# A change to a kernel

A Trainium2 kernel in raw Bass. Each change is traced through the code before it is run; then its result is given, and at the end why.

## The inputs

From the reference program:

~~~python
D_MODEL = 1024
BATCH = 1
SEQ = 256
DEPTH = 1
HGRN_EXPAND = 128
HGRN_WIDTH = D_MODEL
HGRN_HEADS = HGRN_WIDTH // HGRN_EXPAND
HGRN_HEAD_V = HGRN_WIDTH // HGRN_HEADS
HGRN_CHUNK = 16
POOL_WINDOWS = (2, 4, 8, 16)
POOL_GROUPS = len(POOL_WINDOWS)
POOL_WIDTH = D_MODEL
POOL_GROUP_DIM = POOL_WIDTH // POOL_GROUPS
D_FF = 4 * D_MODEL
IN_COLS = 4 * HGRN_WIDTH + POOL_WIDTH + 2 * D_MODEL
DEEPNORM_ALPHA = (2.0 * DEPTH) ** 0.25
DEEPNORM_BETA = (8.0 * DEPTH) ** -0.25
LN_EPS = 1e-5
RMS_EPS = 1e-6
N_MEM = 256
EPS = 1e-6
NEG = -1e30
ROPE_THETA = 10000.0
MOBA_HEADS = 8
MOBA_HD = 64
MOBA_WIDTH = MOBA_HEADS * MOBA_HD
MOBA_BLOCK = 256
MOBA_TOPK = 3
Q_CHUNK = 128
GMLP_GROUPS = 8
GMLP_GD = 64
GMLP_WIDTH = GMLP_GROUPS * GMLP_GD
GMLP_CHUNK = 128
N_BRANCH = 2
IN_COLS_2 = 3 * MOBA_WIDTH + 2 * GMLP_WIDTH + N_BRANCH * D_MODEL
XA_HEADS = 4
XA_HD = 128
XA_WIDTH = XA_HEADS * XA_HD
PEER_HEADS = 8
PEER_NKEYS = 128
PEER_N = PEER_NKEYS * PEER_NKEYS
PEER_DQ = 256
def setup_inputs(seed=0):
    out = dict(first_inputs(seed))
    for name, value in second_inputs(seed + 1).items():
        if name != "x":
            out[name + "_2"] = value
    return out
def setup_inputs(seed=0):
    import zlib
    import numpy as np
    out = dict(_drawn_inputs(seed))
    spreads = {}
    factors = {'lb_logits': 3.216,
     'hgrn_norm_g': 3.805,
     'norm_mix_g_2': 4.353,
     'gmlp_norm_g_2': 6.915,
     'norm_xa_g_2': 8.0,
     'norm_mem_g_2': 8.0,
     'norm_ffn_g_2': 27.84,
     'final_g_2': 31.91}
    for name, (base, spread) in spreads.items():
        noise = np.random.default_rng([zlib.crc32(name.encode()), seed]).standard_normal(out[name].shape)
        drawn = base * np.exp(spread * noise) if base else spread * noise
        out[name] = __import__('jax').numpy.asarray(drawn.astype(out[name].dtype))
    for name, factor in factors.items():
        out[name] = (out[name] * factor).astype(out[name].dtype)
    return out
~~~

## The kernel

This version passes the check below. Parts that the changes do not touch are left out, as marked.

~~~python
from contextlib import ExitStack
import numpy as np
import concourse.bass as bass
import concourse.mybir as mybir
P = 128
T = 256
MT = T // P
D = 1024
DC = D // P
HEADS = 8
CH = 16
NCH = T // CH
# ... lines 13 to 16 left out
XH, XHD = 4, 128
# ... lines 18 to 27 left out
AX = mybir.AxisListType.X
STAGES = [
    ("f", 4, 4), ("q", 4, 4), ("i", 4, 0), ("pv", 4, 4), ("og", 4, 4), ("ga", 4, 4), ("gb", 4, 4),
    ("pool", 1, 4), ("wa", 4, 4), ("wo", 4, 0), ("xka", 1, 1), ("up", 16, 16), ("down", 16, 0),
    ("xv", 2, 2), ("xkb", 1, 1), ("q2", 2, 2), ("k2", 2, 2), ("v2", 2, 2), ("gu", 2, 2), ("gv", 2, 2),
# ... lines 33 to 38 stand in the diff
    BLOCK[_n], RING[_n], GROUPS[_n] = _b, _r, (_nb, _ng)
    _b, _r = _b + _nb, _r + _ng
NBLOCKS = _b
WIDE, WBLOCKS = {}, {}
_w = 0
for _n, _k in [("i", 2), ("wo", 2), ("down", 8), ("wo2", 2), ("xo", 1)]:
    WIDE[_n], WBLOCKS[_n] = _w, _k
    _w += 4
def half_end(b, h=1):
    return 2 * b + h + 1
def group_end(stage, j):
    nb, ng = GROUPS[stage]
    if ng < nb:
        return half_end(BLOCK[stage] + (nb // ng) * (j + 1) - 1)
    per = ng // nb
    return half_end(BLOCK[stage] + j // per, 1 if per == 1 else (j % per) * 2 // per)
# ... lines 55 to 66 left out
VEC = {n: 8 * i for i, n in enumerate(
# ... lines 68 to 80 left out
class Steps:
    def __init__(self, eng, sem):
        self.eng, self.sem, self.n, self.dyn = eng, sem, 0, 0
        self.met = None
    def do(self, ins):
        ins.then_inc(self.sem, 1)
        self.n += 1
    def sync(self):
        self.wait(self.sem, self.dyn + self.n)
    def wait(self, sem, value):
        if self.met and not isinstance(value, int):
            value = self.eng.to_reg(value)
            self.eng.wait_ge(*self.met)
        self.eng.wait_ge(sem, value)
# ... lines 95 to 113 left out
def build(nc, weights, vecs, consts, xT, x, mem, rows, gws, gbs, subkeys, experts, out):
    ctx = ExitStack()
    with ctx:
# ... lines 117 to 126 left out
        def unit(name, u, shape, dt=F32, off=0):
            size = int(np.prod(shape[1:])) * 4
            o = BASE + SMALL + u * UB + off
            assert o + size <= BASE + SMALL + 24 * UB
            return nc.alloc_sbuf_tensor_at(name, shape, dt, offset=o)
        def sem(name):
            return ctx.enter_context(nc.semaphore(name))
# ... lines 134 to 145 left out
        opA, opB = pair("opA", 8, DC), pair("opB", 10, DC)
        both_C = unit("both_C", 12, [P, 2, DC, T], F32R)
        opC = both_C[:, 0, :, :], both_C[:, 1, :, :]
        XF = unit("XF", 14, [P, DC, T])
        Q = unit("Q", 14, [P, HEADS, T])
        FK = unit("FK", 15, [P, HEADS, T])
        KE = unit("KE", 16, [P, HEADS, T])
        G = unit("G", 17, [P, HEADS, T])
        EG = unit("EG", 18, [P, HEADS, T])
        KI = unit("KI", 19, [P, HEADS, T])
        VN = unit("VN", 10, [P, MT, HEADS, P])
        K2 = unit("K2", 15, [P, HEADS, T // QUAD, PAIR])
        K3 = unit("K3", 15, [P, HEADS, MT, QUAD], off=4096)
        KB = unit("KB", 17, [P, HEADS, P], off=4096)
        KN = unit("KN", 17, [P, HEADS, P])
        Q2 = unit("Q2", 18, [P, HEADS, T // QUAD, PAIR])
        Q3 = unit("Q3", 18, [P, HEADS, MT, QUAD], off=4096)
# ... lines 163 to 169 stand in the diff
        GA = unit("GA", 19, [P, DC, T])
        GB = unit("GB", 16, [P, DC, T])
        SQ = unit("SQ", 20, [P, MT, HEADS, P])
        ON = unit("ON", 17, [P, MT, HEADS, P])
        MB = unit("MB", 14, [P, DC, T])
        AM = unit("AM", 18, [P, 4, 2, T])
        MEM = unit("MEM", 21, [P, MT, D])
        XR = unit("XR", 23, [P, MT, D])
        LNR = unit("LNR", 22, [P, 2, D])
# ... lines 179 to 184 left out
        VX = unit("VX", 8, [P, MT, XH * XHD], off=4096)
        XN = unit("XN", 21, [P, MT, D])
# ... lines 187 to 190 left out
        V2 = unit("V2", 17, [P, MT, 512])
        GU = unit("GU", 17, [P, 4, T], off=4096)
        GV = unit("GV", 18, [P, MT, 512])
# ... lines 194 to 270 left out
        psum = ctx.enter_context(nc.psum_tensor("ps", [P, 8, 512], F32))
        def bank(r):
            return psum[:, r % 2, :]
# ... lines 274 to 293 left out
        def wait_query(eng, j, m):
            if m:
                eng.wait_ge(gemm_done, half_end(PQ0 + j))
            else:
                eng.wait_ge(half_done, 5 + j)
# ... lines 299 to 302 left out
        first_in, gemm_done = sem("first_in"), sem("gemm_done")
# ... lines 304 to 312 left out
        dve_step, act_step, pool_step = sem("dve_step"), sem("act_step"), sem("pool_step")
# ... lines 314 to 317 left out
        o_done, sq_done, o_var, o_std = sem("o_done"), sem("sq_done"), sem("o_var"), sem("o_std")
        on_ready, o_ready, pooled_ready, m_ready = (
            sem("on_ready"), sem("o_ready"), sem("pooled_ready"), sem("m_ready"))
# ... lines 321 to 337 left out
        pq_in = {j: sem(f"pq_in{j}") for j in PQW}
        dot_done, gelu_done, coef_ready, dg_ready, up_done = (
            sem("dot_done"), sem("gelu_done"), sem("coef_ready"), sem("dg_ready"), sem("up_done"))
        fin_x, fin_sq, fin_ms, fin_sd, fin_r, fin_y, fin_z, stored = (
# ... lines 342 to 348 stand in the diff
        def wait_drained(eng, stage, j):
            r = RING[stage] + j
            eng.wait_ge(drained[r % 2], r // 2 + 2)
        def wide(eng, stage, n):
            eng.wait_ge(gemm_done, half_end(BLOCK[stage] + WBLOCKS[stage] * (n // 2 + 1) - 1))
            return psum[:, 4 + n, :]
        def wait_wide(eng, stage, n):
            eng.wait_ge(wide_drained, WIDE[stage] + n)
        def wait_stage(eng, stage, n):
            for j in range(max(0, n - 2), n):
                wait_drained(eng, stage, j)
        def has_hi(eng, name, j):
            eng.wait_ge(split_hi, SPLIT[name] + j + 1)
        def has_lo(eng, name, j):
            eng.wait_ge(split_lo, SPLIT[name] + j + 1)
        def two(op, j):
            return op[0][:, 2 * j:2 * j + 2, :], op[1][:, 2 * j:2 * j + 2, :]
        def batch(eng, name, j=0):
            a = AUX[name] + j
            eng.wait_ge(aux_done, a + 1)
            return aux_bank(name, j)
        def drain_aux(ins, name, j=0):
            ins.then_inc(aux_drained[(AUX[name] + j) % 2], 1)
        def wait_aux(eng, name, j=0):
            a = AUX[name] + j
            eng.wait_ge(aux_drained[a % 2], a // 2 + 1)
# ... lines 375 to 387 left out
        def wait_row(eng, it, k):
            if not isinstance(it, int):
                n = LOOPED[0] * TOPK + k
                eng.wait_ge(row_in[UNIT_OF[n]], (it - LOOPED[0]) * 16 + 16 * NTH[n])
                return R[UNIT_OF[n]]
            n = it * TOPK + k
            eng.wait_ge(row_in[UNIT_OF[n]], 16 * NTH[n])
# ... lines 395 to 399 left out
        def _(sp):
            def load_x(h):
                sp.dma_start(XF[:, 4 * h:4 * h + 4, :], xT[:, 4 * h:4 * h + 4, :]).then_inc(x_in[h], 16)
            def load(b, s, after=None):
                if after is not None:
                    sp.wait_ge(gemm_done, after)
# ... lines 406 to 446 left out
        def _(pe):
            def take(s, ready):
                pe.wait_ge(lo_ready, ready)
                return w_hi[s], w_lo[s]
            def free_bank(r):
                pe.wait_ge(drained[r % 2], r // 2 + 1)
            def parts(w, op):
                return ((w[0], op[1]), (w[1], op[0]), (w[0], op[0]))
            def across(dst, w, op, ks, first=True, last=True, k0=0):
                for c in range(2):
                    for i in ks:
                        for n, (a, b) in enumerate(parts(w, op)):
                            mm = pe.matmul(dst[:, c * T:(c + 1) * T], a[:, i, c * P:(c + 1) * P],
# ... lines 460 to 462 left out
                                           skip_group_check=True)
                return mm
            def down(dst, w, op, ks, first=True, last=True, k0=0):
                for m in range(MT):
                    for i in ks:
                        for n, (a, b) in enumerate(parts(w, op)):
                            mm = pe.matmul(dst[:, m * 256:(m + 1) * 256],
# ... lines 470 to 472 left out
                                           skip_group_check=True)
                return mm
            def halves_of(kind, dst, s, op, ready, need=None, first=True, last=True, k0=0, mid=None):
                for h in range(2):
                    if mid and h == 1:
                        mid()
                    w = take(s, ready + h)
                    if need:
                        has_lo(pe, *need[h])
                    kind(dst, w, op, range(4 * h, 4 * h + 4), first and h == 0, last and h == 1, k0
                         ).then_inc(gemm_done, 1)
            def one(stage, j, op, kind, need=None, mid=None):
# ... lines 485 to 490 stand in the diff
                w = raw[b % 4] if j < 2 else PQW[j]
                for h in hs:
                    if h == 0:
                        free_bank(r)
# ... lines 495 to 497 left out
                    for c in range(2):
                        for k in range(4 * h, 4 * h + 4):
                            mm = pe.matmul(bank(r)[:, c * P:(c + 1) * P], w[:, k, c * P:(c + 1) * P],
                                           H4[:, k, m * P:(m + 1) * P], start=(c == 0 and k == 0),
                                           stop=(k == 7), skip_group_check=True)
                    if m:
                        mm.then_inc(gemm_done, 1)
# ... lines 505 to 516 left out
            def wide_groups(stage, op, name=None, mid=None):
                for g in range(2):
                    if mid and g == 1:
                        mid()
                    for k in range(WBLOCKS[stage]):
                        b = BLOCK[stage] + WBLOCKS[stage] * g + k
                        for h in range(2):
# ... lines 524 to 526 left out
                            for m in range(MT):
                                for i in (2 * h, 2 * h + 1):
                                    for n, (a, o) in enumerate(parts(w, op)):
                                        mm = pe.matmul(
# ... lines 531 to 534 left out
                                            skip_group_check=True)
# ... lines 536 to 538 left out
                            mm.then_inc(gemm_done, 1)
            def first_of(name):
                return ((name, 1), (name, 3))
            def halves(stage, j, op, kind, need=None):
                b = BLOCK[stage] + j
                for h in range(2):
# ... lines 545 to 549 left out
                    kind(bank(r), w, op, range(4 * h, 4 * h + 4), k0=-4 * h).then_inc(gemm_done, 1)
# ... lines 551 to 570 left out
            for p in range(4):
# ... lines 572 to 577 left out
                if p % 2:
                    mm.then_inc(gemm_done, 1)
# ... lines 580 to 601 left out
            def cross(n):
                m, q = n // 2, n % 2
                dst = free_aux(*cross_batch(n))
                for h in range(4):
                    hh, t = 4 * q + h, slice(m * P, (m + 1) * P)
                    pe.matmul(dst[:, h * P:(h + 1) * P], KE[:, hh, t], Q[:, hh, t], start=True, stop=True)
                    for k in range(2):
                        pe.matmul(dst[QUAD * k:QUAD * k + PAIR,
                                      h * P + QUAD * k + PAIR:h * P + QUAD * (k + 1)],
                                  K2[:, hh, 2 * m + k, :], Q2[:, hh, 2 * m + k, :], start=True, stop=True,
                                  skip_group_check=True)
# ... lines 613 to 623 left out
            def outputs(m):
# ... lines 625 to 628 left out
                for h in range(HEADS):
                    dst = psum[:, 4 + 2 * m + h // 4, (h % 4) * P:(h % 4 + 1) * P]
                    mm = pe.matmul(dst, PT[:, m, h, :], VN[:, m, h, :], start=(h % 4 == 0), stop=True,
                                   skip_group_check=True)
                if m:
                    for h in range(HEADS):
                        dst = psum[:, 6 + h // 4, (h % 4) * P:(h % 4 + 1) * P]
                        mm = pe.matmul(dst, QB[:, h, :], S[:, h, :], start=False, stop=True,
                                       skip_group_check=True)
                mm.then_inc(o_done, 1)
            def outputs_turn(j):
                if j == 0:
                    pe.wait_ge(on_ready, 1)
                to_across("oT", ON_, j)
            ON_ = ON[:, :, :, :].rearrange("p m h d -> p m (h d)")
            one("pv", 0, opA, across)
            one("pv", 1, opA, across)
            scores(0)
            scores(1)
            one("pv", 2, opA, across)
            scores(2)
            scores(3)
# ... lines 651 to 666 stand in the diff
                one("ga", j, opA, across)
            outputs_turn(0)
            outputs_turn(1)
            one("ga", 3, opA, across)
            outputs_turn(2)
            outputs_turn(3)
            for j in range(4):
                one("gb", j, opA, across)
            def pool_groups(h):
                b = BLOCK["pool"]
                w = take(b % 4, half_end(b, h))
                for g in (2 * h, 2 * h + 1):
                    has_lo(pe, "pooled", g)
                    r = RING["pool"] + g
                    free_bank(r)
                    mm = across(bank(r), w, opB, range(2 * g, 2 * g + 2))
                mm.then_inc(gemm_done, 1)
            pool_groups(0)
            pool_groups(1)
            one("wa", 0, opC, across, first_of("o"))
# ... lines 687 to 705 left out
            def up_block(s, ready, need=None):
                dst = up_banks(s)
                for h in range(2):
                    w_up, w_down = take((b0 + s) % 4, ready + h)
                    if need:
                        has_lo(pe, *need[h])
                    for c in range(2):
                        for k in range(4 * h, 4 * h + 4):
                            pe.matmul(dst[:, c, :], w_up[:, k, c * P:(c + 1) * P], both_C[:, :, k, :],
                                      start=(k == 0), stop=False, skip_group_check=True)
                            mm = pe.matmul(dst[:, c, 0:T], w_down[:, k, c * P:(c + 1) * P], both_C[:, 0, k, :],
                                           start=False, stop=(k == 7), skip_group_check=True)
                    mm.then_inc(gemm_done, 1)
            for s in range(4):
                free_bank(r0 + s)
                up_block(s, half_end(b0 + s, 0), first_of("ln1") if s == 0 else None)
            with pe.Fori(1, 4) as i:
                for s in range(4):
                    pe.wait_ge(drained[(r0 + s) % 2], i * 2 + ((r0 + s) // 2 + 1))
                    up_block(s, i * 8 + half_end(b0 + s, 0))
# ... lines 726 to 732 stand in the diff
                    to_across("h2T", XN, j)
            one("xkb", 0, opB, across, mid=turn_mixed)
            one("q2", 0, opC, across, first_of("h2"))
            one("q2", 1, opC, across)
# ... lines 737 to 743 stand in the diff
                else:
                    pe.wait_ge(quad_read, 2)
                for part in range(2):
                    for h in range(4):
                        rw = slice(32 * h, 32 * h + 32)
                        dst = psum[:, 4 + h, :]
                        mm = pe.matmul(dst[:, 0:P], QR[rw, a, part, 0:P], KR[rw, a, part, 0:P],
                                       start=(part == 0), stop=(part == 1), skip_group_check=True)
                        mm = pe.matmul(dst[:, P:3 * P], QR[rw, a, part, P:T], KR[rw, a, part, :],
                                       start=False, stop=(part == 1), skip_group_check=True)
                mm.then_inc(quad_done, 1)
            def att_turn(a):
                pe.wait_ge(att_p, a + 1)
                for h in range(4):
                    for n in range(3):
                        mm = pe.transpose(psum[:, 4 + h, n * P:(n + 1) * P],
                                          AS[:, h, n * P:(n + 1) * P], ident)
                mm.then_inc(quad_done, 1)
            def att_values(a):
                pe.wait_ge(att_t, a + 1)
                if a == 0:
                    wait_stage(pe, "v2", 2)
                dst = free_aux(f"pv{a}")
                for h in range(4):
# ... lines 768 to 770 left out
                    pe.matmul(o, V2[:, 0, vs], ATT[:, h, 0:T], start=True, stop=False,
                              skip_group_check=True)
                    mm = pe.matmul(o[:, P:T], V2[:, 1, vs], ATT[:, h, T:3 * P], start=False,
                                   stop=True, skip_group_check=True)
                mm.then_inc(aux_done, 1)
            def spatial(n):
                dst = free_aux("z", n)
                for c in range(2):
                    for m in range(MT):
                        for half in range(2):
                            g = 2 * (2 * n + c) + half
                            mm = pe.matmul(dst[64 * half:64 * half + 64,
                                               (c * MT + m) * P:(c * MT + m + 1) * P],
                                           GV[:, m, g * 64:(g + 1) * 64], WS[:, g, :],
                                           start=True, stop=True, skip_group_check=True)
                mm.then_inc(aux_done, 1)
            att_scores(0)
# ... lines 788 to 796 stand in the diff
            att_turn(1)
            one("ga2", 2, opC, across)
            att_values(1)
            one("ga2", 3, opC, across)
            one("gb2", 0, opC, across)
            one("gb2", 1, opC, across)
# ... lines 803 to 806 left out
            one("gb2", 2, opC, across)
            one("gb2", 3, opC, across)
            for j in range(2):
                halves("ma", j, AT, across, "at")
            for j in range(2):
                halves("gm", j, GM, across, "gm")
            def side_half(stage, op, g, m, k, h):
                nk = WBLOCKS[stage]
                b = BLOCK[stage] + nk * g + k
                w = take(b % 4, half_end(b, h))
                for i in (2 * h, 2 * h + 1):
                    for n, (a, o) in enumerate(parts(w, op)):
                        mm = pe.matmul(psum[:, 4 + 2 * m + g, :], o[:, 4 * k + i, m * P:(m + 1) * P],
# ... lines 820 to 822 left out
                                       skip_group_check=True)
                if m:
                    mm.then_inc(gemm_done, 1)
# ... lines 826 to 831 left out
            def both_sides(stage, op, name):
                nk = WBLOCKS[stage]
                for k in range(nk):
                    b = BLOCK[stage] + k
                    for h in range(2):
                        w = take(b % 4, half_end(b, h))
                        has_lo(pe, name, 2 * k + h)
                        for m in range(MT):
                            for i in (2 * h, 2 * h + 1):
                                for n, (a, o) in enumerate(parts(w, op)):
                                    mm = pe.matmul(psum[:, 4 + 2 * m, :], o[:, 4 * k + i, m * P:(m + 1) * P],
# ... lines 843 to 845 left out
                                                   skip_group_check=True)
                        mm.then_inc(gemm_done, 1)
# ... lines 848 to 854 left out
            def cross_query(m, pieces):
                r = RING["xq"] + m
                for k, h in pieces:
# ... lines 858 to 868 left out
                    if m:
                        mm.then_inc(gemm_done, 1)
# ... lines 871 to 890 left out
            def cross_values(m):
                wait_stage(pe, "xv", 2)
# ... lines 893 to 945 left out
            def sums(it, g):
                m = it // 8
                pe.wait_ge(dg_ready, 8 * it + g + 1)
                for k in range(*PICKS[it][g]):
                    rows_ = wait_row(pe, it, k)
                    for n in range(2):
                        mm = pe.matmul(psum[:, 4 + 2 * m + n, :], DIAG[:, k, :],
                                       rows_[:, D + n * 512:D + (n + 1) * 512],
                                       start=(it % 8 == 0 and k == 0), stop=True,
                                       skip_group_check=True)
# ... lines 956 to 994 left out
        def _(act):
            st = Steps(act, act_step)
            def upper(s, in_at, halves_=(0, 1)):
                for h in halves_:
                    act.wait_ge(raw_ready[s], in_at)
                    act.activation(w_hi[s][:, 4 * h:4 * h + 4, :], raw[s][:, 4 * h:4 * h + 4, :],
                                   ACT.Copy).then_inc(hi_ready, 1)
# ... lines 1002 to 1005 left out
            for h in range(2):
                ks = slice(4 * h, 4 * h + 4)
                act.wait_ge(x_in[h], 16)
                act.activation(opA[0][:, ks, :], XF[:, ks, :], ACT.Copy).then_inc(split_hi, 1)
# ... lines 1010 to 1013 left out
            act.activation(w_hi[1][:, 0:4, :], raw[1][:, 0:4, :], ACT.Copy).then_inc(hi_ready, 1)
            upper(1, 16, halves_=(1,))
            split_to = [1]
            def ahead(b):
                while split_to[0] < min(b, BLOCK["pq"] - 1):
                    split_to[0] += 1
                    upper(split_to[0] % 4, 16 * (split_to[0] // 4 + 1))
            def upper_half(b, h):
                split_to[0] = b
                upper(b % 4, 16 * (b // 4 + 1), halves_=(h,))
            def evac(stage, j, dst, func, further=True):
                pb = group(act, stage, j)
# ... lines 1026 to 1031 stand in the diff
                pa = batch(act, name, j)
                if gain is None:
                    return act.activation(two(op, j)[0], v3(pa, 2), ACT.Copy).then_inc(split_hi, 1)
                for c in (2 * j, 2 * j + 1):
                    g = vec[:, VEC[gain] + c:VEC[gain] + c + 1]
                    src = pa[:, (c % 2) * T:(c % 2 + 1) * T]
                    ins = act.activation(op[0][:, c, :], src, ACT.Copy, scale=g)
                    if c % 2 == 0:
                        st.do(ins)
                ins.then_inc(split_hi, 1)
            act.wait_ge(lb_diff, 1)
            act.activation(lbd[:, :], lbd[:, :], ACT.Exp).then_inc(lb_exp, 1)
            ahead(2)
            for j in range(4):
                evac("f", j, FK[:, 2 * j:2 * j + 2, :], ACT.Sigmoid)
            act.wait_ge(f_ready, 1)
            act.activation(KE[:, :, :], FK[:, :, :], ACT.Ln).then_inc(logf_ready, 1)
            for j in range(2):
                evac("q", j, Q[:, 2 * j:2 * j + 2, :], ACT.Silu)
# ... lines 1051 to 1053 left out
            for j in range(2, 4):
                evac("q", j, Q[:, 2 * j:2 * j + 2, :], ACT.Silu)
            act.wait_ge(kd_ready, 1)
            act.activation(KE[:, :, :], KE[:, :, :], ACT.Exp).then_inc(ke_exp, 1)
            ahead(14)
            for j in range(4):
                evac("pv", j, PV[:, 2 * j:2 * j + 2, :], ACT.Copy, further=j < 3)
            for q in range(2):
                drain_aux(act.activation(KN[:, 4 * q:4 * q + 4, :], v3(batch(act, "kT", q), 4), ACT.Copy),
# ... lines 1063 to 1069 stand in the diff
                               psum[:, 4 + 2 * m:6 + 2 * m, :].rearrange("p a b -> p (a b)"), ACT.Square
                               ).then_inc(sq_done, 1)
            act.dma_start(MEM[:, :, :], mem.rearrange("(m p) d -> p m d", p=P)).then_inc(mem_in, 16)
            for j in range(4):
                evac("ga", j, GA[:, 2 * j:2 * j + 2, :], ACT.Sigmoid)
# ... lines 1075 to 1090 stand in the diff
            act.wait_ge(mem_in, 16)
            for m in range(MT):
                st.do(act.activation(SQ[:, m].rearrange("p h t -> p (h t)"),
                                     MEM[:, m, :], ACT.Square, accum_out=msq[:, m:m + 1]))
            ahead(31)
            st.sync()
            act.activation(mrs[:, :], msq[:, :], ACT.Copy).then_inc(mem_sq, 1)
# ... lines 1098 to 1100 left out
            for j in range(4):
                ahead(31 + j)
                act.wait_ge(m_ready, j + 1)
                hi_of(j, AM[:, j], opA)
            for j in range(4):
                hi_turned("memT", j, opB, "memg")
                ahead(35 + min(j, 1))
            ahead(BLOCK["wo"] + 5)
# ... lines 1109 to 1118 left out
            with act.Fori(0, 4) as i:
                for s in range(4):
                    act.wait_ge(gemm_done, i * 8 + half_end(b0 + s))
                    act.activation(US[:, s % 2], up_banks(s)[:, :, 0:T], ACT.Copy).then_inc(up_copied, 1)
# ... lines 1123 to 1133 left out
            ahead(BLOCK["down"] + 4)
            act.wait_ge(x_res, 2)
            act.dma_start(LNR[:, :, :], rows[2:4, :].partition_broadcast(P)).then_inc(rows_in, 16)
            ahead(BLOCK["xkb"])
# ... lines 1138 to 1144 left out
            def scaled(n):
                act.wait_ge(rms_rst, n)
                act.activation(XN[:, 1, :], XR[:, 1, :], ACT.Copy, scale=rst[:, 1:2]).then_inc(rms_z, 1)
            act.wait_ge(gemm_done, half_end(BLOCK["down"] + 15))
            act.dma_start(GR[:, :], rows[4:5, 0:512].rearrange("a n -> (a n)").partition_broadcast(P)
                          ).then_inc(gml_in, 16)
            act.dma_start(WS[:, :, :], gws).then_inc(gml_in, 16)
# ... lines 1152 to 1158 stand in the diff
                if m == 0:
                    st.do(ins)
# ... lines 1161 to 1167 stand in the diff
                if j == 1:
                    ahead(BLOCK["q2"] + 1)
            evac("xkb", 0, KX[:, 2:4, :], ACT.Copy, further=False)
# ... lines 1171 to 1177 stand in the diff
                    for m in range(MT):
                        sl = slice(0, P) if m == 0 else slice(P, 3 * P)
                        ins = act.activation(AS[:, h, sl], AS[:, h, sl], ACT.Exp,
                                             bias=amx[:, 2 * h + m:2 * h + m + 1],
# ... lines 1182 to 1185 left out
            def turned(a, n, src, dst):
                act.wait_ge(quad_done, n)
                act.activation(dst, src, ACT.Copy).then_inc(att_t, 1)
            warm(ACT.Exp)
            exps(0)
            for j in range(2):
# ... lines 1192 to 1198 stand in the diff
            for m in range(MT):
                ins = act.activation(ZB[:, 0].rearrange("p a b c -> p (a b c)"), GV[:, m, :],
                                     ACT.Square, accum_out=ssq[:, m, 1:2])
                if m == 0:
# ... lines 1203 to 1206 left out
            for j in range(2):
                evac("ga2", j, GA2[:, 2 * j:2 * j + 2, :], ACT.Sigmoid)
            turned(1, 4, psum[:, 4:8, 0:384], ATT[:, :, :])
            for j in range(2, 4):
                evac("ga2", j, GA2[:, 2 * j:2 * j + 2, :], ACT.Sigmoid)
            hi_of(1, v3(batch(act, "pv1"), 2), AT)
            for j in range(4):
                evac("gb2", j, GB2[:, 2 * j:2 * j + 2, :], ACT.Sigmoid)
                if j == 1:
                    for n in range(2):
                        act.wait_ge(gm_ready, n + 1)
                        hi_of(n, ZB[:, n].rearrange("p c m t -> p c (m t)"), GM)
            ahead(BLOCK["gm"] + 1)
            for j in range(4):
# ... lines 1221 to 1224 left out
                else:
                    act.wait_ge(gemm_done, half_end(BLOCK["ma"] + 1))
                    act.dma_start(LNR[:, :, :], rows[5:7, :].partition_broadcast(P)).then_inc(rows2_in, 16)
            ahead(BLOCK["wo2"] + 3)
            act.wait_ge(gemm_done, half_end(BLOCK["gm"] + 1))
# ... lines 1230 to 1243 left out
            def hi_side(m, q):
                act.activation(opB[0][:, 4 * q:4 * q + 4, m * P:(m + 1) * P],
                               v3(batch(act, *norm_turn(m, q)), 4), ACT.Copy).then_inc(split_hi, 1)
            def cross_rows(m):
                if m:
                    act.wait_ge(gemm_done, half_end(xq + 1))
# ... lines 1250 to 1252 left out
                drain(act.activation(QN[:, m, :], bank(RING["xq"] + m), ACT.Copy, scale=rst[:, m:m + 1]),
                      "xq", m)
            def cross_across(m):
                name = ("qTa", "qTb")[m]
                drain_aux(act.activation(QX[:, :, m * P:(m + 1) * P], v3(batch(act, name), 4), ACT.Copy), name)
# ... lines 1258 to 1267 left out
            def cross_turned(m, n):
                act.wait_ge(quad_done, 7 + 4 * m + n)
                act.activation(XT[:, 2 * n:2 * n + 2, :, m * P:(m + 1) * P],
                               psum[:, 4 + 2 * m + n, :].rearrange("p (h s t) -> p h s t", h=2, s=2),
                               ACT.Copy).then_inc(xt_second if n else att_t, 1)
            def values_hi(m):
                act.activation(AXo[0][:, :, m * P:(m + 1) * P], v3(batch(act, ("xpva", "xpvb")[m]), 4),
                               ACT.Copy).then_inc(split_hi, 1)
            def rows_across(name, m):
                drain_aux(act.activation(H4[:, 0:4, m * P:(m + 1) * P], v3(batch(act, name, 0), 4),
# ... lines 1278 to 1315 left out
            def head_scores(j, m):
                name = scores_of(j, m)
                act.wait_ge(xn_r, 3 + m)
                drain_aux(act.activation(SC[:, m, 2 * j:2 * j + 2, :], v3(batch(act, *name)[:, 0:T], 2),
# ... lines 1320 to 1343 left out
            def queries(j, m):
                drain(act.activation(QP[:, :, m * P:(m + 1) * P], v3(wait_query(act, j, m), 2), ACT.Copy),
                      "pq", QUERIES.index((j, m)))
            queries(0, 0)
            drain_aux(act.activation(SC[:, 0, 0:2, :], v3(batch(act, *scores_of(0, 0))[:, 0:T], 2), ACT.Copy),
# ... lines 1349 to 1384 left out
            for it in range(1, 15):
                one_, two_ = pass_queries(it)
                late_ = pass_queries(it - 1)[1] if it > 1 else (0, 1)
                for g in range(8):
# ... lines 1389 to 1401 left out
                    if it == 14 and g == 0:
                        act.wait_ge(fin_x, 1)
                        square(0, 0, slice(0, D)).then_inc(fin_sq, 1)
# ... lines 1405 to 1410 left out
            square(1, 1, slice(512, D)).then_inc(fin_sq, 1)
            last_root(1)
            act.wait_ge(fin_r, 2)
            act.activation(YO[:, 1, 512:D], XN[:, 1, 512:D], ACT.Copy, scale=rst[:, 1:2]).then_inc(fin_z, 1)
            act.wait_ge(fin_z, 1)
            act.dma_start(out[P:2 * P, 512:D], YO[:, 1, 512:D]).then_inc(stored, 16)
        @block.vector
        def _(dve):
            st = Steps(dve, dve_step)
            for s in range(2):
                dve.engine_nop().then_inc(drained[s], 1)
# ... lines 1422 to 1429 left out
            def lo_of(j, src, op, name):
                lower(j, src, op, name).then_inc(split_lo, 1)
            def lo_drained(name, batch_, jb):
                wait_aux(dve, batch_, jb)
                dve.engine_nop().then_inc(split_lo, 1)
            def lo_turned(name, batch_, j, op, gain=None):
                pa = batch(dve, batch_, j)
                if gain is None:
                    ins = lower(j, v3(pa, 2), op, name)
                else:
                    has_hi(dve, name, j)
                    for c in (2 * j, 2 * j + 1):
                        ins = dve.scalar_tensor_tensor(
                            out=op[1][:, c, :], in0=pa[:, (c % 2) * T:(c % 2 + 1) * T],
                            scalar=V(gain, c), in1=op[0][:, c, :], op0=ALU.mult, op1=ALU.subtract)
                        if c % 2 == 0:
                            st.do(ins)
                drain_aux(ins, batch_, j)
                lo_drained(name, batch_, j)
# ... lines 1449 to 1475 left out
            V = lambda n, c: vec[:, VEC[n] + c:VEC[n] + c + 1]
# ... lines 1477 to 1550 left out
            def levels_near():
# ... lines 1552 to 1560 left out
                dve.engine_nop().then_inc(levels_ready, 1)
# ... lines 1562 to 1584 left out
            def masked(batch_, m, q, mask):
                pa = batch(dve, *batch_)
# ... lines 1587 to 1590 left out
                drain_aux(ins, *batch_)
# ... lines 1592 to 1624 left out
            for q in range(2):
                drain_aux(dve.tensor_copy(S[:, 4 * q:4 * q + 4, :], v3(batch(dve, "state", q), 4)), "state", q)
# ... lines 1627 to 1629 left out
            for q in range(2):
                masked(("sx23", q), 1, q, xm)
            st.then(dve.tensor_tensor(sumB[:, 4:6, o:], sumA[:, 6:8, o:], sumA[:, 6:8, o - 8:o + T - 8],
                                      ALU.add))
            ahead_low(21)
            for g in range(4):
                pooled(g)
            ahead_low(22)
            for m in range(MT):
                dve.wait_ge(sq_done, m + 1)
                st.do(dve.tensor_reduce(st16[:, HEADS * m:HEADS * m + HEADS], SQ[:, m], AX, ALU.add))
# ... lines 1641 to 1681 stand in the diff
                st.do(dve.scalar_tensor_tensor(out=MB[:, 2 * j, :], in0=pb[:, 0:T], scalar=V("ps", 2 * j),
                                               in1=GB[:, 2 * j, :], op0=ALU.mult, op1=ALU.mult))
                drain(dve.scalar_tensor_tensor(out=MB[:, 2 * j + 1, :], in0=pb[:, T:], scalar=V("ps", 2 * j + 1),
                                               in1=GB[:, 2 * j + 1, :], op0=ALU.mult, op1=ALU.mult),
# ... lines 1686 to 1694 left out
            dve.tensor_scalar(mrs[:, :], mrs[:, :], 1.0 / D, RMS_EPS, ALU.mult, ALU.add
# ... lines 1696 to 1702 left out
            for j in range(4):
                pb = group(dve, "wa", j)
                drain(dve.tensor_tensor(AM[:, j], v3(pb, 2), GA[:, 2 * j:2 * j + 2, :], ALU.mult),
# ... lines 1706 to 1769 left out
            for j in range(4):
                pa = batch(dve, "ln1T", j)
# ... lines 1772 to 1778 left out
                drain_aux(ins, "ln1T", j)
                wait_aux(dve, "ln1T", j)
                dve.engine_nop().then_inc(ln_op, 1)
# ... lines 1782 to 1826 left out
            for stage, dst in (("q2", QR), ("k2", KR)):
                for j in range(2):
                    ahead_low(BLOCK[stage] + j + 2)
                    pb = group(dve, stage, j)
# ... lines 1831 to 1833 left out
                    drain(dve.tensor_tensor(dst[:, j, 1, :], R1[:, 1, :], R2[:, 0, :], ALU.add), stage, j)
# ... lines 1835 to 1856 left out
            dve.engine_nop().then_inc(quad_read, 1)
# ... lines 1858 to 1861 left out
            dve.engine_nop().then_inc(quad_read, 1)
# ... lines 1863 to 1867 left out
            def att_out(a):
                pa = batch(dve, f"pv{a}")
                drain_aux(lower(a, v3(pa, 2), AT, "at"), f"pv{a}")
# ... lines 1871 to 1884 left out
            for n in range(2):
                ahead_low(BLOCK["gb2"] + 3 + n)
                pa = batch(dve, "z", n)
                bs = BS[:, 2 * n:2 * n + 2, :]
                for m in range(MT):
                    ins = dve.tensor_tensor(
# ... lines 1891 to 1894 left out
                drain_aux(ins, "z", n)
# ... lines 1896 to 1901 left out
            for j in range(4):
                if j % 2 == 0:
                    ahead_low(BLOCK["gm"] + j // 2)
                pb = group(dve, "ma", j)
                drain(dve.tensor_tensor(MA[:, 2 * j:2 * j + 2, :], v3(pb, 2),
                                        GA2[:, 2 * j:2 * j + 2, :], ALU.mult), "ma", j)
            wait_stage(dve, "ma", 4)
            for j in range(4):
                pb = group(dve, "gm", j)
                drain(dve.tensor_tensor(AM[:, j], v3(pb, 2), GB2[:, 2 * j:2 * j + 2, :], ALU.mult),
# ... lines 1912 to 1921 left out
            def residual_side(stage, n, m, g):
                if stage == "wo2" and g == 0:
                    dve.wait_ge(gemm_done, half_end(BLOCK["wo2"] + 1))
                elif m:
                    dve.wait_ge(gemm_done, half_end(BLOCK["wo2"] + 3 if stage == "wo2" else BLOCK["xo"] + g))
# ... lines 1927 to 1929 left out
                dve.tensor_tensor(xs, xs, psum[:, 4 + 2 * m + g, :], ALU.add).then_inc(wide_drained, 1)
# ... lines 1931 to 1941 left out
            def lo_side(m, q):
                pa = batch(dve, *norm_turn(m, q))
                has_hi(dve, *norm_parts(m, q))
                sl = (slice(None), slice(4 * q, 4 * q + 4), slice(m * P, (m + 1) * P))
                drain_aux(dve.tensor_tensor(opB[1][sl], v3(pa, 4), opB[0][sl], ALU.subtract), *norm_turn(m, q))
# ... lines 1947 to 1965 left out
            def values_lo(m):
                name = ("xpva", "xpvb")[m]
                pa = batch(dve, name)
                has_hi(dve, *values_parts(m))
                ts = slice(m * P, (m + 1) * P)
                drain_aux(dve.tensor_tensor(AXo[1][:, :, ts], v3(pa, 4), AXo[0][:, :, ts], ALU.subtract), name)
                lo_drained("ax", name, 0)
            def rows_across(name, m):
                drain_aux(dve.tensor_copy(H4[:, 4:8, m * P:(m + 1) * P], v3(batch(dve, name, 1), 4)), name, 1)
# ... lines 1975 to 2322 left out
        def _(pool):
# ... lines 2324 to 2326 left out
            def free_slot(n):
# ... lines 2328 to 2331 left out
                elif OPENED[n][1] is not None:
                    pool.wait_ge(gemm_done, OPENED[n][1])
# ... lines 2334 to 2345 left out
def kernel(**inputs):
# ... lines 2347 to 2349 left out
    def k1024(w):
        c = w.shape[1] // 256
        return w.reshape(8, P, c, 256).transpose(2, 1, 0, 3).reshape(c, P, 2048)
    def k512(w):
        return w.reshape(4, P, 2, 2, 256).transpose(2, 1, 3, 0, 4).reshape(2, P, 2048)
    def wide(w):
        k, n = w.shape[0] // 512, w.shape[1] // 512
        return w.reshape(k, 4, P, n, 512).transpose(3, 0, 2, 1, 4).reshape(n * k, P, 2048)
    w_in = a["w_in"][0]
    c = lambda n: slice(n * 1024, (n + 1) * 1024)
    q_, f_, i_, og_, pv_, ga_, gb_ = (w_in[:, c(n)] for n in range(7))
# ... lines 2361 to 2374 stand in the diff
    ]
    weights = np.concatenate(pieces)
    assert weights.shape[0] == NBLOCKS
    col = lambda v: v.reshape(8, P).T
# ... lines 2379 to 2418 left out
~~~

## The check

Each version is built for the chip and then run in the instruction-level simulator with its race detector on. The run must end, and the outputs must be finite and agree with the reference within bounds. A version can fail by a data race, a semaphore race, a deadlock, NaN or inf, wrong values, a read of memory that it has not written, or a refusal by the build. The simulator fills memory that was never written with NaN and refuses most reads of bytes that still belong to an earlier tile.

## Change 1, to the kernel above

~~~diff
--- before.py
+++ after.py
@@ -33,6 +33,7 @@
     ("ga2", 4, 4), ("gb2", 4, 4), ("ma", 2, 4), ("gm", 2, 4), ("wo2", 4, 0), ("xq", 2, 2),
     ("xo", 2, 0), ("pq", 8, 16),
 ]
+BY_ROWS = ("og", "xv", "v2", "gv")
 BLOCK, RING, GROUPS = {}, {}, {}
 _b = _r = 0
 for _n, _nb, _ng in STAGES:
@@ -163,7 +164,7 @@
         QB = unit("QB", 21, [P, HEADS, P])
         PT = unit("PT", 20, [P, MT, HEADS, P])
         S = unit("S", 21, [P, HEADS, P], off=4096)
-        OG = unit("OG", 22, [P, HEADS, T])
+        OG = unit("OG", 22, [P, MT, D])
         PV = unit("PV", 23, [P, DC, T])
         sumA = unit("sumA", 12, [P, DC, T + 16])
         sumB = unit("sumB", 12, [P, 6, T + 16], off=8 * (T + 16) * 4)
@@ -342,7 +343,10 @@
             sem("fin_x"), sem("fin_sq"), sem("fin_ms"), sem("fin_sd"), sem("fin_r"), sem("fin_y"),
             sem("fin_z"), sem("stored"))
         def group(eng, stage, j):
-            eng.wait_ge(gemm_done, group_end(stage, j))
+            if stage in BY_ROWS:
+                eng.wait_ge(gemm_done, half_end(BLOCK[stage] + j // 2 * 2 + 1, j % 2))
+            else:
+                eng.wait_ge(gemm_done, group_end(stage, j))
             return bank(RING[stage] + j)
         def drain(ins, stage, j):
             ins.then_inc(drained[(RING[stage] + j) % 2], 1)
@@ -485,6 +489,22 @@
                 r, b = RING[stage] + j, BLOCK[stage] + j
                 free_bank(r)
                 halves_of(kind, bank(r), b % 4, op, half_end(b, 0), need, mid=mid)
+            def by_rows(stage, g, k, op):
+                b = BLOCK[stage] + 2 * g + k
+                for m in range(MT):
+                    r = RING[stage] + 2 * g + m
+                    if k == 0:
+                        free_bank(r)
+                    for h in range(2):
+                        w = take(b % 4, half_end(b, h))
+                        for i in (2 * h, 2 * h + 1):
+                            for n, (a, o) in enumerate(parts(w, op)):
+                                mm = pe.matmul(bank(r), o[:, 4 * k + i, m * P:(m + 1) * P],
+                                               a[:, 2 * i:2 * i + 2, :].rearrange("p a b -> p (a b)"),
+                                               start=(k == 0 and i == 0 and n == 0),
+                                               stop=(k == 1 and i == 3 and n == 2), skip_group_check=True)
+                        if m:
+                            mm.then_inc(gemm_done, 1)
             def query(j, m, hs=(0, 1)):
                 i, b = QUERIES.index((j, m)), PQ0 + j
                 r = RING["pq"] + i
@@ -651,16 +671,16 @@
             one("pv", 3, opA, across)
             keys_turn(0)
             keys_turn(1)
-            one("og", 0, opA, across)
+            by_rows("og", 0, 0, opA)
             cross(0)
             cross(1)
-            one("og", 1, opA, across)
+            by_rows("og", 0, 1, opA)
             state(0)
             state(1)
-            one("og", 2, opA, across)
+            by_rows("og", 1, 0, opA)
             cross(2)
             cross(3)
-            one("og", 3, opA, across)
+            by_rows("og", 1, 1, opA)
             outputs(0)
             outputs(1)
             for j in range(3):
@@ -726,7 +746,7 @@
             wait_drained(pe, "up", 14)
             wide_groups("down", HT, "h")
             for j in range(2):
-                one("xv", j, opB, down)
+                by_rows("xv", 0, j, opB)
             def turn_mixed():
                 pe.wait_ge(rms_z, 2)
                 for j in range(4):
@@ -737,7 +757,7 @@
             for j in range(2):
                 one("k2", j, opC, across)
             for j in range(2):
-                one("v2", j, opC, down)
+                by_rows("v2", 0, j, opC)
             def att_scores(a):
                 if a == 0:
                     wait_stage(pe, "k2", 2)
@@ -788,9 +808,9 @@
             for j in range(2):
                 one("gu", j, opC, across)
             att_turn(0)
-            one("gv", 0, opC, down)
+            by_rows("gv", 0, 0, opC)
             att_scores(1)
-            one("gv", 1, opC, down)
+            by_rows("gv", 0, 1, opC)
             att_values(0)
             one("ga2", 0, opC, across)
             one("ga2", 1, opC, across)
@@ -1026,6 +1046,11 @@
                 drain(act.activation(dst, v3(pb, 2), func), stage, j)
                 if further:
                     ahead(BLOCK[stage] + j + 3)
+            def evac_rows(stage, j, dst, func, further=True):
+                pb = group(act, stage, j)
+                drain(act.activation(dst, pb, func), stage, j)
+                if further:
+                    ahead(BLOCK[stage] + j + 3)
             def hi_of(j, src, op):
                 act.activation(two(op, j)[0], src, ACT.Copy).then_inc(split_hi, 1)
             def hi_turned(name, j, op, gain=None):
@@ -1063,7 +1088,7 @@
                           "kT", q)
             ahead(BLOCK["pv"] + 6)
             for j in range(4):
-                evac("og", j, OG[:, 2 * j:2 * j + 2, :], ACT.Sigmoid)
+                evac_rows("og", j, OG[:, j % 2, 512 * (j // 2):512 * (j // 2) + 512], ACT.Sigmoid)
             for m in range(MT):
                 act.wait_ge(o_done, m + 1)
                 act.activation(SQ[:, m].rearrange("p h t -> p (h t)"),
@@ -1075,16 +1100,15 @@
                 if j == 0:
                     act.wait_ge(o_var, 1)
                     act.activation(st16[:, :], st16[:, :], ACT.Sqrt).then_inc(o_std, 1)
-                if j == 2:
+                if j == 1:
                     for g in range(4):
                         act.wait_ge(pooled_ready, g + 1)
                         hi_of(g, PV[:, 2 * g:2 * g + 2, :], opB)
+                if j >= 2:
+                    hi_turned("oT", 2 * j - 4, opC, "hg")
+                    hi_turned("oT", 2 * j - 3, opC, "hg")
             for j in range(4):
                 evac("gb", j, GB[:, 2 * j:2 * j + 2, :], ACT.Sigmoid)
-                if j == 0:
-                    for g in range(4):
-                        act.wait_ge(o_ready, g + 1)
-                        hi_of(g, OG[:, 2 * g:2 * g + 2, :], opC)
                 if j == 2:
                     has_lo(act, "pooled", 3)
                     act.dma_start(XR[:, :, :], x.rearrange("(m p) d -> p m d", p=P)).then_inc(xr_in, 16)
@@ -1152,7 +1176,7 @@
             act.dma_start(BS[0:64, :, :], gbs[0].partition_broadcast(64)).then_inc(gml_in, 16)
             act.dma_start(BS[64:128, :, :], gbs[1].partition_broadcast(64)).then_inc(gml_in, 16)
             ahead(BLOCK["xkb"])
-            evac("xv", 0, VX[:, :, 0:256], ACT.Copy, further=False)
+            evac_rows("xv", 0, VX[:, 0, :], ACT.Copy, further=False)
             for m in range(MT):
                 act.wait_ge(x_new, m + 1)
                 ins = act.activation(XN[:, m, :], XR[:, m, :], ACT.Square, accum_out=ssq[:, m, 0:1])
@@ -1161,7 +1185,7 @@
             ins.then_inc(rms_sq, 1)
             root(1)
             scaled(1)
-            evac("xv", 1, VX[:, :, 256:512], ACT.Copy, further=False)
+            evac_rows("xv", 1, VX[:, 1, :], ACT.Copy, further=False)
             ahead(BLOCK["q2"])
             for j in range(4):
                 hi_turned("h2T", j, opC, "mixg")
@@ -1171,7 +1195,7 @@
             ahead(BLOCK["q2"] + 2)
             ahead(BLOCK["v2"] + 1)
             for j in range(2):
-                evac("v2", j, V2[:, :, 256 * j:256 * j + 256], ACT.Copy)
+                evac_rows("v2", j, V2[:, j, :], ACT.Copy)
             def exps(a):
                 act.wait_ge(att_max, a + 1)
                 for h in range(4):
@@ -1192,7 +1216,7 @@
                 evac("gu", j, GU[:, 2 * j:2 * j + 2, :], ACT.Gelu_apprx_tanh)
             turned(0, 2, psum[:, 4:8, 0:384], ATT[:, :, :])
             for j in range(2):
-                evac("gv", j, GV[:, :, 256 * j:256 * j + 256], ACT.Gelu_apprx_tanh)
+                evac_rows("gv", j, GV[:, j, :], ACT.Gelu_apprx_tanh)
             exps(1)
             hi_turned("pv0", 0, AT)
             wait_stage(act, "gv", 2)
@@ -1641,41 +1665,30 @@
             st.sync()
             dve.tensor_scalar(st16[:, :], st16[:, :], 1.0 / P, RMS_EPS, ALU.mult, ALU.add
                               ).then_inc(o_var, 1)
+            wait_stage(dve, "og", 4)
+            for m in range(MT):
+                st.do(dve.tensor_tensor(OG[:, m, :], psum[:, 4 + 2 * m:6 + 2 * m, :].rearrange("p a d -> p (a d)"),
+                                        OG[:, m, :], ALU.mult))
             ahead_low(23)
             dve.wait_ge(o_std, 1)
             st.then(dve.reciprocal(st16[:, :], st16[:, :]))
             for m in range(MT):
                 ins = dve.tensor_tensor(
-                    ON[:, m], psum[:, 4 + 2 * m:6 + 2 * m, :].rearrange("p a (h d) -> p (a h) d", d=P),
+                    ON[:, m], OG[:, m, :].rearrange("p (h d) -> p h d", d=P),
                     st16[:, HEADS * m:HEADS * m + HEADS].rearrange("p (h d) -> p h d", d=1)
                     .broadcast_to([P, HEADS, P]), ALU.mult)
                 if m == 0:
                     st.do(ins)
             ins.then_inc(on_ready, 1)
             ahead_low(24)
-            def normed(j):
-                pa = batch(dve, "oT", j)
-                if j == 0:
-                    wait_stage(dve, "og", 4)
-                for h in (2 * j, 2 * j + 1):
-                    ins = dve.scalar_tensor_tensor(
-                        out=OG[:, h, :], in0=pa[:, (h % 2) * T:(h % 2 + 1) * T], scalar=V("hg", h),
-                        in1=OG[:, h, :], op0=ALU.mult, op1=ALU.mult)
-                    if h % 2 == 0:
-                        st.do(ins)
-                drain_aux(ins, "oT", j)
-                wait_aux(dve, "oT", j)
-                dve.engine_nop().then_inc(o_ready, 1)
-            normed(0)
-            normed(1)
             for g in range(4):
                 lo_of(g, PV[:, 2 * g:2 * g + 2, :], opB, "pooled")
             ahead_low(25)
-            normed(2)
-            normed(3)
+            lo_turned("o", "oT", 0, opC, "hg")
+            lo_turned("o", "oT", 1, opC, "hg")
             ahead_low(26)
-            for j in range(4):
-                lo_of(j, OG[:, 2 * j:2 * j + 2, :], opC, "o")
+            lo_turned("o", "oT", 2, opC, "hg")
+            lo_turned("o", "oT", 3, opC, "hg")
             ahead_low(29)
             def pool_out(j):
                 pb = group(dve, "pool", j)
@@ -2361,14 +2374,14 @@
     w2 = a["w_in_2"][0]
     order = np.arange(512).reshape(2, 4, 2, 32).transpose(0, 2, 1, 3).reshape(-1)
     pieces = [
-        k1024(f_), k1024(q_), wide(i_), k1024(pv_), k1024(og_), k1024(ga_), k1024(gb_),
+        k1024(f_), k1024(q_), wide(i_), k1024(pv_), wide(og_), k1024(ga_), k1024(gb_),
         a["w_pool"][0].reshape(4, 2, P, 256).transpose(2, 0, 1, 3).reshape(1, P, 2048),
         k1024(a["w_a"][0]), wide(a["w_out"][0]), k1024(a["xa_w_kv_2"][0][:, :256]),
         k1024(a["w_up"][0]),
         wide(a["w_down"][0]),
-        k1024(a["xa_w_kv_2"][0][:, 512:]), k1024(a["xa_w_kv_2"][0][:, 256:512]),
-        k1024(w2[:, 0:512][:, order]), k1024(w2[:, 512:1024][:, order]), k1024(w2[:, 1024:1536]),
-        k1024(w2[:, 1536:2048]), k1024(w2[:, 2048:2560]), k1024(w2[:, 2560:3584]),
+        wide(a["xa_w_kv_2"][0][:, 512:]), k1024(a["xa_w_kv_2"][0][:, 256:512]),
+        k1024(w2[:, 0:512][:, order]), k1024(w2[:, 512:1024][:, order]), wide(w2[:, 1024:1536]),
+        k1024(w2[:, 1536:2048]), wide(w2[:, 2048:2560]), k1024(w2[:, 2560:3584]),
         k1024(w2[:, 3584:4608]), k512(a["moba_w_proj_2"][0]), k512(a["gmlp_w_proj_2"][0]),
         wide(a["w_out_2"][0]), wide(a["xa_w_q_2"][0]), wide(a["xa_w_o_2"][0]),
         k1024(a["peer_w_q_2"][0]),
~~~

### Trace

1. Hunks in order.
- `BY_ROWS` names og, xv, v2, gv.
- `OG` (unit 22) becomes `[P, MT, D]`.
- `group` gets a new `gemm_done` target for those stages.
- `by_rows` is added on PE, with banks 0/1, the weight slots and `gemm_done`.
- og, xv, v2 and gv now call it.
- `evac_rows` is added on ACT. Destinations are `OG[:, j%2, ...]`, `VX[:,0/1,:]`, `V2[:,j,:]`, `GV[:,j,:]`.
- ACT's pooled split moves from ga j==2 to j==1. `hi_turned("oT",...)` runs at ga j==2,3, and the `o_ready` waits go.
- DVE multiplies PSUM 4..7 by OG, builds `ON` from OG, and uses `lo_turned("o","oT",...)` in place of `normed`.
- og, xv, v2 and gv weights are packed by `wide`.

2. Packing. `wide` on 1024x1024 gives blocks n*2+k, each `[P, 4*512]`. `by_rows` uses b = BLOCK+2g+k, so g is the column half and k the K half. Viewed as `[P,8,256]`, row i of four is `a[:, 2*i:2*i+2, :]`, 512 contiguous values. Half h holds i = 2h, 2h+1, so planes 4h..4h+3, the same planes `upper` splits. The stationary operand is chunk 4k+i at m. For the 512-column stages n = 1, giving two blocks and g = 0. The 512 fp32 output fills exactly one bank, and both operands are in SBUF. Legal and correct.

3. Do PSUM partials survive? Block (g,0) starts banks r and r+1 at i=0, n=0; (g,1) never starts. og's RING base is 12: g=0 uses r=12,13 (banks 0,1) and g=1 uses 14,15. Between k=0 and k=1 stand `cross` (aux banks) for og and `att_scores(1)` (banks 4..7) for gv. Neither is `bank(r)`. Each bank holds one whole-width group, so no other group's start clears its bits.

4. `gemm_done` count. `if m:` gives two increments per block, as `half_end` needs. For og (block 16), j=0 waits half_end(17,0)=35. That increment follows every m=0 matmul of block 17, and matmuls complete in program order. j=1 waits 36, j=2 waits 39, j=3 waits 40. xv j=0,1 wait on its second block's halves. The m=1 half increment also follows m=0's read of that half, so a reload cannot overtake it.

5. Bank release. og g=0 waits pv 2 and pv 3 drained; ACT drains both before taking kT. g=1 waits og 0 and og 1, whose data end with block 17. ga 0 needs og 2. One drain per ring index remains.

6. Can the later evac starve weights? `ahead(BLOCK["pv"] + 6)` splits to 18 before og 0's evac, so block 17 has its upper part. After og 0 comes 19, after og 1 comes 20, and block 19 is ready before evac og 2. For gv, gu 0's evac already splits gv+1 and gu 1's splits gv+2. xv has `ahead(BLOCK["xkb"])` first. On DVE, a wait for upper 19 ahead of what `cross(0)` and `cross(1)` need would close a cycle, but lines 1562 to 1624 are partly unprinted. The printed `ahead_low(21)` follows the sx23 masks and their drains, by which time PE has passed `cross(3)`; ACT's 21 comes from evac og 2. No cycle in the printed part.

7. gv with attention. PE: gu 0, gu 1, `att_turn(0)`, gv k=0, `att_scores(1)`, gv k=1. `att_scores(1)` needs `quad_read` 2. ACT's `turned(0, 2, ...)` comes before evac gv 0, so the first ATT copy does not wait for gv. `exps(1)` already stood after both gv evacs. The DVE lines around `quad_read` are partly left out; nothing printed there waits for gv.

8. OG values and order. Evac j=2g+m writes row m, columns 512g. `wait_stage(dve,"og",4)` waits for the last two drains, and ACT is FIFO. DVE reads banks 4..7 after `sq_done` 2, so ACT's Square reads and PE's outputs are over. The multiply has one PSUM and one SBUF input. Both multiplies are `st.do`. Is the same-engine OG read fenced? `st.then(dve.reciprocal(...))` lies between; its body is unprinted, but the reciprocal's own result is read next, so its sync is needed and `sync` waits for the running total, both OG steps included. The statistics still come from ungated o, and gate, rstd and gain commute.

9. opC takes new early writes: does it overlay live data? sumA takes 8*272*4 = 8704 bytes from unit 12, and sumB ends at 15232, inside both_C. ACT writes opC at ga j==2, after `pooled_ready` 4 at j==1. DVE's own later writes wait in `has_hi` for ACT's, so they follow too. The split at j==1 follows evac ga 1, a matmul issued after `outputs(1)`, so VN is finished.

10. Turn sequence. After ga 2 PE does turns 0 and 1, with `on_ready` coming from DVE, whose `ahead_low(23)` is met by ga 0's evac (23). ACT splits oT 0,1 after ga 2's `ahead(25)`; DVE passes `ahead_low(24)`, pooled lows and `ahead_low(25)`, then lowers 0 and 1 and drains. PE ga 3 needs only low 23. ACT then does `ahead(26)`, and turn 2 needs oT 0's drain, which does not depend on 26. DVE passes 26 and takes oT 2,3. gb 2 needs low 26; `ahead_low(29)` fills as gb evacs reach 27, 28, 29. No circle.

11. Counts and removed waits. `split_hi` and `split_lo` keep pooled four, then o four. `lo_turned` waits `has_hi` before reading, so ACT and DVE do not read that aux bank together; `lo_drained` keeps `wait_aux`. The removed `wait_stage` moved earlier. `o_ready` has no printed waiter left. ACT's gain read of `vec` follows `f_ready` and `on_ready` from DVE; the vector load's wait is unprinted.

12. Other readers. V2 and GV are read as `[:, m, cols]`, matching row evacs; VX is filled the same way, though its reading lines are left out. XR's DMA over PV waits `has_lo` pooled 3. LNR over unit 22 comes far after ON.

13. Weighing. The riskiest access is ACT writing opC over the pooling sums, closed by `act.wait_ge(pooled_ready, g + 1)` one turn earlier. What remains is a possible cycle through unprinted DVE weight splits, with no printed evidence for it. The forecast is that the version passes.

Verdict before the run: it passes the check (chance of passing: 84 in 100).

### Result

The version passed the check. It also gave the right result on a Trainium2 chip.

## Why change 1 passed

A near version failed with a data race:

~~~text
PsumBankConflict: PSUM bank conflict (core 0): DVE READ(ps) and the earlier Activation READ(ps) both use PSUM bank 4, partitions 0-31, and nothing orders them: the earlier instruction is Activation instruction #74 and engine DVE is only synchronized with Activation instructions through #73.
Prior Instruction I-5954 : ACT Activation wait:S[o_done]>=1 out=[dt.float32@SQ_91_set:[[2048, 128], [1, 1024]]] in=[dt.float32@ps_set+2048:[[4096, 128], [1, 1024]], 0, 1, 0] func=ActivationFunctionType.Square  update:S[sq_done]++1
[cut]
~~~

From that version to this one:

~~~diff
--- before.py
+++ after.py
@@ -1660,9 +1660,4 @@
                 pooled(g)
             ahead_low(22)
-            wait_stage(dve, "og", 4)
-            for m in range(MT):
-                dve.wait_ge(o_done, m + 1)
-                st.do(dve.tensor_tensor(OG[:, m, :], psum[:, 4 + 2 * m:6 + 2 * m, :].rearrange("p a d -> p (a d)"),
-                                        OG[:, m, :], ALU.mult))
             for m in range(MT):
                 dve.wait_ge(sq_done, m + 1)
@@ -1671,4 +1666,8 @@
             dve.tensor_scalar(st16[:, :], st16[:, :], 1.0 / P, RMS_EPS, ALU.mult, ALU.add
                               ).then_inc(o_var, 1)
+            wait_stage(dve, "og", 4)
+            for m in range(MT):
+                st.do(dve.tensor_tensor(OG[:, m, :], psum[:, 4 + 2 * m:6 + 2 * m, :].rearrange("p a d -> p (a d)"),
+                                        OG[:, m, :], ALU.mult))
             ahead_low(23)
             dve.wait_ge(o_std, 1)
~~~

The easiest place to break is the new multiply of PSUM banks 4 to 7 by the gate `OG`. Banks 4 and 5 (m = 0) and 6 and 7 (m = 1) are also read by ACT's `ACT.Square`, which increments `sq_done` on completion. The tensor engine's `o_done` shows only that the outputs are written, and it releases both readers at once.

The near version placed the multiply behind `dve.wait_ge(o_done, m + 1)`. The message shows the result: a DVE read and Activation #74, the Square waiting on `o_done` >= 1, both use bank 4 with nothing ordering them. Two reads are enough. The PSUM page of the Trainium skill says a collision between two engines on one bank and quadrant includes reads against reads, so the rule is in both message and skill page.

This version places the multiply after the loop with `dve.wait_ge(sq_done, m + 1)`. The second pass waits for 2, so both Square instructions have completed before DVE touches any of the four banks. Since each Square itself waited for `o_done`, the matmul writes are finished too. `wait_stage(dve, "og", 4)` covers the last two og drains, so the gate rows are in `OG`. The old kernel read these outputs on DVE for `ON`, behind the same `sq_done` waits.

The trace in hindsight. The forecast was right. Step 8 decided it: the multiply comes after `sq_done` 2, so ACT's Square reads are over, which is exactly the ordering the near version lacked. The recounted values hold: `gemm_done` 35, 36, 39 and 40 for og, `ahead` values 18 to 21 in step 6, and 15232 bytes of pooling sums inside the 16384 of `both_C`. At least five points rested on left-out lines: the body of `st.then` in step 8, the DVE splits in step 6, the DVE lines near `quad_read` in step 7, the wait for the vector load in step 11 and the reads of `VX` in step 12. The pass shows no deadlock or race came from them in this program.

To carry over. When a change adds a vector-engine read of PSUM banks that the scalar engine also reads, check that the two reads are ordered, as here by a wait on the other reader's completion semaphore, and not only each behind the matmul's, because two unordered reads of one bank and quadrant already conflict.
